# A change to a kernel

A Trainium2 kernel in raw Bass for eight cores. Each change is traced through the code before it is run; then its result is given, and at the end why.

## The inputs

From the reference program:

~~~python
D_MODEL = 1024
BATCH = 4
SEQ = 4096
DEPTH = 1
N_META = 16
CONV_WIDTH = D_MODEL
CONV_KERNEL = 31
POOL_WIDTH = D_MODEL
POOL_WINDOWS = (2, 4, 8, 16)
N_POOL_GROUPS = len(POOL_WINDOWS)
POOL_GROUP_DIM = POOL_WIDTH // N_POOL_GROUPS
N_BRANCHES = 2
D_FF = int(math.ceil(8 * D_MODEL / 3 / 256) * 256)
D_IN = 2 * CONV_WIDTH + POOL_WIDTH + N_BRANCHES * D_MODEL
RMS_EPS = 1e-6
LN_EPS = 1e-5
kernel_name = "hybrid_conv_pool_gated_encoder_block"
def setup_inputs(seed: int = 0) -> dict:
    key = jax.random.key(seed)
    ks = jax.random.split(key, 24)
    f32 = jnp.float32
    L, D = DEPTH, D_MODEL
    def nrm(k, shape, fan_in):
        return jax.random.normal(k, shape, f32) * (fan_in ** -0.5)
    def gain(k, shape):
        return 1.0 + 0.05 * jax.random.normal(k, shape, f32)
    return {
        "x": jax.random.normal(ks[0], (BATCH, SEQ, D), f32),
        "meta_tokens": jax.random.normal(ks[1], (N_META, D), f32),
        "g_mix": gain(ks[2], (L, D)),
        "w_in": nrm(ks[3], (L, D, D_IN), D),
        "b_gate": 0.02 * jax.random.normal(ks[4], (L, N_BRANCHES * D), f32),
        "w_dw": nrm(ks[5], (L, CONV_KERNEL, CONV_WIDTH), CONV_KERNEL),
        "b_dw": 0.02 * jax.random.normal(ks[6], (L, CONV_WIDTH), f32),
        "ln_g": gain(ks[7], (L, CONV_WIDTH)),
        "ln_b": 0.02 * jax.random.normal(ks[8], (L, CONV_WIDTH), f32),
        "w_conv_out": nrm(ks[9], (L, CONV_WIDTH, D), CONV_WIDTH),
        "w_pool": nrm(ks[10], (L, N_POOL_GROUPS, POOL_GROUP_DIM, POOL_GROUP_DIM), POOL_GROUP_DIM),
        "pool_scale": gain(ks[11], (L, POOL_WIDTH)),
        "w_pool_out": nrm(ks[12], (L, POOL_WIDTH, D), POOL_WIDTH),
        "w_o": nrm(ks[13], (L, D, D), D),
        "g_ffn": gain(ks[14], (L, D)),
        "w_ffn_gate": nrm(ks[15], (L, D, D_FF), D),
        "w_ffn_up": nrm(ks[16], (L, D, D_FF), D),
        "w_ffn_down": nrm(ks[17], (L, D_FF, D), D_FF),
        "g_final": gain(ks[18], (D,)),
    }
~~~

## The kernel

This version passes the check below. Parts that the changes do not touch are left out, as marked.

~~~python
import numpy as np
import ml_dtypes
import concourse.bass as bass
import concourse.mybir as mybir
from concourse.bass_utils import run_bass_kernel_spmd
F32 = mybir.dt.float32
BF16 = mybir.dt.bfloat16
ALU = mybir.AluOpType
AF = mybir.ActivationFunctionType
D = 1024
KC = 8
SEQ = 4096
BATCH = 4
NMETA = 16
DFF = 2816
NFC = DFF // 128
NCORES = 8
TOK = 2048
TT = 1024
NT = TOK // TT
NB = 2
HALO = 16
HALF = (TOK + 2 * HALO) // 2
HW = 528
XROWS = TOK + 2 * HALO
WINS = (2, 4, 8, 16)
RMS_EPS = 1e-6
LN_EPS = 1e-5
RING = 16
UNIT = 1024
REPN = 7 * HW + 524
ROWT = 104
NROW = XROWS // ROWT
BLK = 416
NBLK = XROWS // BLK
PC_BGA, PC_BGB, PC_LNG, PC_LNB, PC_PSC, PC_BDW, PC_EPS = 0, 8, 16, 32, 48, 56, 72
PC_COLS = 73
P1_STEPS = """
v3 v3 p6 v3 x2 v3 x2 v3 x2 k0
v4 x2 v4 x2 v4 p7 v4 x2 k1
v4 x2 v5 x2 v5 x2 v5 x2 p4 k2
v5 x2 v5 x2 v6 x4 p5 k3
v6 x2 v6 x2 v6 x2 v6 x2 k4
v7 v7 p2 x1 v7 x2 k5
v7 x2 v7 x1 k6
p3 x3 c7 x3 S1 e7 p0/ T p0/ S2 x2 S3 x2 n0 n1 p1 n2 n3 x4 M n4 n5 n6 n7
""".split()
NSG = 4
PE_VT = (6, 7)
def schedule():
    st = [("gain",), ("chain", 0, 0), ("chain", 0, 1), ("prod", 0, 0)]
    def row(n):
        if n + 2 < NROW:
            st.append(("chain", 0, n + 2))
        st.append(("ut", 0, n))
        if n + 1 < NROW:
            st.append(("prod", 0, n + 1))
    for n in range(4):
        row(n)
    for b in range(NBLK):
        for c, more in ((0, (4,)), (1, (5,)), (2, (6, 7))):
            st.append(("vg", 0, c, b))
            for d in more:
                if 4 * b + d < NROW:
                    row(4 * b + d)
    st += [("vgdone", 0, c) for c in range(3)] + [("upark", 0)]
    blocks, due = {}, []
    def pools(c, k):
        for _ in range(k):
            b = blocks[c] = blocks.get(c, -1) + 1
            st.append(("pool", 0, c, b))
        if b == NBLK - 1:
            due.extend(("pass", 0, c, half, j) for half in range(2) for j in range(c // 2 + 2))
    for s in P1_STEPS:
        k = int(s[1:2] or 0) if s not in ("T", "M") else 0
        if s[0] == "v":
            b = blocks[s] = blocks.get(s, -1) + 1
            st.append(("vg", 0, k, b))
            if b == NBLK - 1:
                st.append(("vgdone", 0, k))
        elif s[0] == "p":
            pools(k, NBLK if len(s) == 2 else 2 if k not in blocks else 3)
        elif s[0] == "x":
            st.extend(due[:k])
            del due[:k]
        elif s[0] == "k":
            st += [("conv", 0, k, 0), ("conv", 0, k, 1)]
        elif s == "M":
            st += [("merge", 0, g) for g in range(4)]
        else:
            st += [{"c": ("conv", 0, k, 0), "e": ("conv", 0, k, 1), "S": ("S%d" % k, 0), "T": ("stats", 0), "n": ("norm", 0, k)}[s[0]]]
    assert not due
    st.append(("S1", 1))
    pairs = [(c, b) for c in range(KC) for b in range(NB)]
    for i in range(NT):
        st += [("gates", i) + p for p in pairs[:NSG]]
        if i == 0:
            st += [("stats", 1), ("S2", 1), ("S3", 1), ("aload", 0, 0), ("aload", 0, 1), ("spark", 1)]
        st += [("po", i) + p for p in pairs[:2]]
        for n, p in enumerate(pairs):
            st.append(("co", i) + p)
            if n + NSG < 16:
                st.append(("gates", i) + pairs[n + NSG])
            if n + 2 < 16:
                st.append(("po", i) + pairs[n + 2])
            if n == 9:
                st += [("xres", i, t) for t in range(3)]
        for s in range(8):
            st.append(("wo", i, s))
            if s:
                st.append(("vchain", i, s - 1))
            if s:
                st.append(("vprod", i, s - 1))
        st += [("vchain", i, 7), ("wodone", i), ("ffn", i, 0, 0), ("ffn", i, 1, 0), ("vt", i, 6), ("vprod", i, 7), ("vt", i, 7),
               ("ffn", i, 0, 1), ("ffn", i, 1, 1)]
        nxt = i + 1 < NT
        if nxt:
            st += [("uload", i + 1), ("sload", 1), ("dload", 1, 0), ("dload", 1, 1)]
        for f in range(2, NFC):
            st += [("ffn", i, f, 0), ("ffn", i, f, 1)]
            if nxt and f % 2 == 1 and f < 19:
                c = (f - 3) // 2
                st.append(("norm", 1, c))
                if c + 2 < KC:
                    st.append(("dload", 1, c + 2))
# ... lines 126 to 130 left out
STEPS = schedule()
def units_of(st):
    k, a = st[0], st[1:]
    if k == "vg":
        return [f"gate{a[1]}", f"val{a[1]}"]
    if k == "co":
        return [f"co{a[1]}"]
    if k == "wo":
        return [f"wo{c}" for c in range(KC)]
    if k == "ffn":
        return [f"fg{a[1]}", f"fu{a[1]}"]
    if k == "down":
        return [f"fd{a[1]}_{t}" for t in range(NFC // 2)]
    names = {"pool": ("pool",), "conv": ("cw",), "gates": ("gA", "gB"), "merge": ("pw", "qw")}.get(k, ())
    return [f"{n}{a[1]}" for n in names]
# ... lines 146 to 172 left out
GROUPS = [g for st in STEPS for g in groups_of(st)]
G = {key: n for n, (key, _) in enumerate(GROUPS)}
ORD = {}
for _key, _stream in GROUPS:
    ORD[_key] = 1 + sum(s == _stream for _, s in GROUPS[:G[_key]])
SEQ_U = []
FREE = {}
# ... lines 180 to 186 left out
TAKE = {k: li for li, k in enumerate(SEQ_U)}
UNITS = list(dict.fromkeys(n for _, n in SEQ_U))
NU = len(UNITS)
SLOW = {(i, f"fd0_{t}"): (NFC // 2) * i + t + 1 for i in range(NT) for t in range(NFC // 2)}
LAST_USE = {}
for _n, _st in enumerate(STEPS):
    for _u in units_of(_st):
        LAST_USE[_st[1], _u] = _n
NORMS = []
SQUARES = []
# ... lines 197 to 208 left out
NI = {k: n for n, k in enumerate(NORMS)}
SI = {k: n for n, k in enumerate(SQUARES)}
VROWS = [k for k in NORMS if k[0] == "v"]
UB = {k: n % 3 for n, k in enumerate(VROWS)}
BY_PE = {k for k in VROWS if k[2] in PE_VT}
TR = {k: 16 * sum(x not in BY_PE and UB[x] == UB[k] for x in VROWS[:n + 1]) for n, k in enumerate(VROWS)}
VG = [st[1:] for st in STEPS if st[0] == "vg"]
POOLS = list(dict.fromkeys(st[2] for st in STEPS if st[0] == "pool"))
PO_N = {c: n for n, c in enumerate(POOLS)}
PASSES = {c: 2 * sum(x // 2 + 1 for x in POOLS[:n]) for n, c in enumerate(POOLS)}
AT = (0, 1, 2, 0, 1, 0, 1, 0)
AT_N = [sum(AT[x] == AT[c] for x in range(c + 1)) for c in range(KC)]
CV = [st[2:] for st in STEPS if st[0] == "conv"]
SUMS = [cv for cv in CV if cv[0]]
XUSES = (3, 3, 2)
def sg_before(a):
    n = VG.index(a)
    return max(0, n - 1)
def build_nc():
    nc = bass.Bass("TRN2", target_bir_lowering=False)
    xe = nc.dram_tensor("xe", [XROWS, D], F32, kind="ExternalInput")
    wst = nc.dram_tensor("wst", [NU, 128, UNIT], F32, kind="ExternalInput")
    wpt_d = nc.dram_tensor("wpt", [128, 4 * 512], F32, kind="ExternalInput")
    pc_d = nc.dram_tensor("pc", [128, PC_COLS], F32, kind="ExternalInput")
    gb_d = nc.dram_tensor("gb", [128, 3 * D], F32, kind="ExternalInput")
    id_d = nc.dram_tensor("ident", [128, 128], BF16, kind="ExternalInput")
    sel_d = nc.dram_tensor("sel", [128, 128], F32, kind="ExternalInput")
    ic_d = nc.dram_tensor("invc", [128, 32], F32, kind="ExternalInput")
    a_d = nc.dram_tensor("a_scr", [NT * KC, 2, 128, HW], BF16, kind="Internal")
    u_d = nc.dram_tensor("u_scr", [128, KC, NB, 512], BF16, kind="Internal")
    m_d = nc.dram_tensor("m_scr", [KC, 128, NB * 512], BF16, kind="Internal")
    n_d = nc.dram_tensor("n_scr", [NT * KC, 128, 1024], BF16, kind="Internal")
    c_d = nc.dram_tensor("c_scr", [KC, 128, 1024], F32, kind="Internal")
    s_d = nc.dram_tensor("s_scr", [2, 128, 512], F32, kind="Internal")
    gm_d = nc.dram_tensor("gm", [1, D], F32, kind="ExternalInput")
    out_d = nc.dram_tensor("out", [TOK, D], F32, kind="ExternalOutput")
    base0 = (nc.sbuf_base + 63) // 64 * 64
    top = nc.sbuf_top
    def alloc_at(name, shape, dt, off):
        return nc.alloc_sbuf_tensor_at(name, list(shape), dt, offset=off)
    class Area:
        def __init__(self, start, end):
            self.cur = start
            self.end = end
        def get(self, name, shape, dt):
            size = int(np.prod(shape[1:])) * mybir.dt.size(dt)
            off = self.cur
            self.cur += (size + 63) // 64 * 64
            assert self.cur <= self.end, (name, self.cur, self.end)
            return alloc_at(name, shape, dt, off)
        def hole(self, size):
            off = self.cur
            self.cur += size
            assert self.cur <= self.end, (size, self.cur, self.end)
            return Area(off, off + size)
# ... lines 264 to 271 left out
    stats = fix.get("stats", [128, len(NORMS), 4], F32)
# ... lines 273 to 291 left out
    x0 = [alloc_at(f"x0_{s}", [128, D], F32, r_d.cur + 4 * D * s) for s in range(8)]
# ... lines 293 to 298 left out
    rep = [r_rep.get(f"rep{i}", [128, 8 * HW], BF16) for i in range(2)]
# ... lines 300 to 320 left out
    sq = r_s.get("sq", [128, 2, 512], F32)
# ... lines 322 to 324 left out
    mean = r_n.get("mean", [128, 512], F32)
    rstd = r_n.get("rstd", [128, 512], F32)
# ... lines 327 to 334 left out
    psum = [nc.alloc_psum_tensor(f"ps{i}", [128, 512], F32) for i in range(8)]
    def bank(key):
        return psum[G[key] % 8]
    def sem(name):
        return nc.alloc_semaphore(name)
    s_mm, s_dt = sem("s_mm"), sem("s_dt")
    s_ev = {name: sem("s_" + name) for name in dict.fromkeys(x for _, x in GROUPS)}
    s_sq, s_me, s_rs, s_nrm = sem("s_sq"), sem("s_me"), sem("s_rs"), sem("s_nrm")
    s_cq, s_acc, s_sum = sem("s_cq"), sem("s_acc"), sem("s_sum")
    s_pass, s_edge, s_m2T, s_mB = (sem("s_" + x) for x in ("pass", "edge", "m2T", "mB"))
    s_const, s_wps = sem("s_const"), sem("s_wps")
    s_mean, s_root, s_rstd, s_sub, s_mul, s_swish = (sem("s_" + x) for x in ("mean", "root", "rstd", "sub", "mul", "swish"))
    s_mg = sem("s_mg")
    d_sp, d_sl = sem("d_sp"), sem("d_sl")
    d_cp = [sem(f"d_cp{i}") for i in range(2)]
    d_cl = [sem(f"d_cl{i}") for i in range(2)]
    d_gm = sem("d_gm")
# ... lines 352 to 356 left out
    d_x0 = [sem(f"d_x0{i}") for i in range(8)]
    d_out = [sem(f"d_out{i}") for i in range(8)]
    d_as = [[sem(f"d_as{i}{b}") for b in range(3)] for i in range(NT)]
    d_rep = [sem(f"d_rep{i}") for i in range(2)]
    d_n = [[sem(f"d_n{i}{c}") for c in range(KC)] for i in range(NT)]
    d_act = [sem(f"d_act{o}") for o in range(2)]
    d_up, d_ub, d_m2 = sem("d_up"), sem("d_ub"), sem("d_m2")
    d_mp = [sem(f"d_mp{i}") for i in range(2)]
    d_tr = [sem(f"d_tr{i}") for i in range(3)]
    def wt(i, name):
        return ring[TAKE[i, name] % RING]
    def pcc(col, c):
        return pc[:, col + c:col + c + 1]
    def conv_out(c, hf):
        return dB[c % 2] if hf else d_sb[:, c, :, :]
    def ln_in(i, c):
        return (lb[c % 2][:], lbh[c % 2][:]) if i else (d_sb[:, c, :, :], ash[:, c, :, :])
    def added(c, hf):
        return 2 * (SUMS.index((c, hf)) + 1)
    def stat(key):
        n = NI[key]
        return [stats[:, n, k:k + 1] for k in range(4)]
    def norm_rows(key):
        return ROWT if key[0] == "u" else 128
    def tensor_program(e):
        def begin(key):
            g = G[key]
            if g >= 8:
                before, stream = GROUPS[g - 8]
                e.wait_ge(s_ev[stream], ORD[before])
            return psum[g % 8]
        def have(i, name):
            li = TAKE[i, name]
            e.wait_ge(d_w[li % RING], 16 * (li // RING + 1))
            return ring[li % RING]
        def mm8(out, w, rhs_of):
            for k in range(KC):
                m = e.matmul(out, lhsT=w[:, k * 128:(k + 1) * 128], rhs=rhs_of(k), start=(k == 0), stop=(k == KC - 1))
            return m
        u2 = uT[:].rearrange("p k a m -> p k (a m)")
        for st in STEPS:
# ... lines 398 to 410 left out
            elif kind == "vg":
                c, b = st[2], st[3]
                e.wait_ge(s_ev["ut"], 4 * b + 4)
                for name in ("gate", "val"):
                    w = have(i, f"{name}{c}")
                    o = begin((name,) + st[1:])
                    mm8(o[:, 0:BLK], w, lambda k: u2[:, k, b * BLK:(b + 1) * BLK]).then_inc(s_mm, 1)
            elif kind == "gain":
                e.wait_ge(s_const, 2)
                e.wait_ge(d_gm, 16)
                for h in range(2):
# ... lines 422 to 425 left out
                w = have(i, f"pool{c}")
                o = begin(st)
                mm8(o[:, 0:BLK], w, lambda k: u2[:, k, b * BLK:(b + 1) * BLK]).then_inc(s_mm, 1)
            elif kind == "conv":
                c, n = st[2], st[3]
                w = have(i, f"cw{c}")
                e.wait_ge(d_rep[n], 32 * (c + 1))
                for r in range(2):
                    o = begin(("conv", i, c, n, r))
                    for q in range(4):
                        for j in range(4):
                            g = 4 * r + j
                            m = e.matmul(o[32 * j:32 * j + 32, :], lhsT=w[:, (4 * g + q) * 32:(4 * g + q) * 32 + 32],
# ... lines 439 to 497 left out
            elif kind == "ffn":
                f, b = st[2], st[3]
                if f == 0:
                    for s in range(4 * b, 4 * b + 4):
                        if s in PE_VT:
                            e.wait_ge(s_ev["vt"], ORD["vt", i, s])
                        else:
                            e.wait_ge(d_tr[UB["v", i, s]], TR["v", i, s])
# ... lines 506 to 509 left out
            elif kind == "down":
                h, q = st[2], st[3]
                if h == 0:
                    e.wait_ge(s_ev["fT"], ORD["fu", i, NFC - 1, q])
                tiles = range(4 * q, 4 * q + 4)
                def part(s, o, t):
                    w = have(i, f"fd{h}_{t}") if q == 0 and s == 0 else wt(i, f"fd{h}_{t}")
                    for j in range(2):
                        m = e.matmul(o[:], lhsT=fT[:, 2 * t + j, s * 128:(s + 1) * 128], rhs=w[:, j * 512:(j + 1) * 512],
                                     start=(t == 0 and j == 0), stop=(t == NFC // 2 - 1 and j == 1))
                    return m
# ... lines 521 to 530 left out
                            m = part(s, o, t)
                            if t == NFC // 2 - 1:
                                m.then_inc(s_mm, 1)
                            elif (h, q, s) == (0, 1, 7):
                                m.then_inc(s_dt, 1)
    def scalar_program(e):
        def square(key, src, n, acc, scratch):
            if SI[key] > 0:
                e.wait_ge(s_sq, SI[key])
            e.activation(out=scratch, in_=src, func=AF.Square, scale=1.0 / 32.0, accum_out=acc[0:n, :]).then_inc(s_sq, 1)
        for st in STEPS:
            kind, i = st[0], st[1] if len(st) > 1 else 0
            if kind == "gain":
                for h in range(2):
                    e.wait_ge(s_mm, G["gain", h] + 1)
                    e.activation(out=gb[:, 0, h * 512:(h + 1) * 512], in_=bank(("gain", h))[:], func=AF.Copy).then_inc(s_ev["gain"], 1)
            elif kind == "chain":
                idx = st[2]
                e.wait_ge(d_x0[idx % 8], 16 * (idx // 8 + 1))
                square(("u", i, idx), x0[idx % 8][0:ROWT, :], ROWT, stat(("u", i, idx))[0], sqj0[0:ROWT, :])
            elif kind == "upark":
                e.wait_ge(d_wpt, 16)
                e.wait_ge(d_pc, 16)
                for g in range(4):
                    for ee in range(2):
                        x = e.activation(out=wps[:, g, ee * 256:ee * 256 + 256], in_=wpt[:, g, ee * 256:ee * 256 + 256],
                                         func=AF.Copy, scale=pcc(PC_PSC, 2 * g + ee))
                    x.then_inc(s_wps, 1)
                e.activation(out=hbg[:], in_=pc[:, PC_BGA:PC_BGA + 16], func=AF.Copy, scale=0.5).then_inc(s_wps, 1)
            elif kind == "vchain":
                s = st[2]
                e.wait_ge(s_ev["wo"], ORD["wo", i, s, 1])
                square(("v", i, s), h1[s][:], 128, stat(("v", i, s))[0], sqj[:])
            elif kind in ("ut", "vt"):
# ... lines 565 to 568 left out
                src3 = bank(st).bitcast(BF16)[:].rearrange("p (k c) -> p k c", k=KC)[:, :, 0:n]
                e.activation(out=dst[:, :, c0:c0 + n], in_=src3, func=AF.Copy).then_inc(s_ev[kind], 1)
            elif kind == "vg":
                key = ("gate",) + st[1:]
# ... lines 573 to 575 left out
                e.activation(out=sg[VG.index(st[1:]) % 2][:], in_=bank(key)[:, 0:BLK], func=AF.Tanh,
                             scale=0.5).then_inc(s_ev["sg"], 1)
            elif kind == "pool":
                c, b = st[2], st[3]
# ... lines 580 to 583 left out
                e.wait_ge(s_mm, G[st] + 1)
                e.activation(out=p2[:, b * BLK:(b + 1) * BLK], in_=bank(st)[:, 0:BLK], func=AF.Copy).then_inc(s_ev["psb"], 1)
            elif kind == "conv":
                c, hf = st[2], st[3]
# ... lines 588 to 593 left out
                for r in range(2):
                    key = ("conv", i, c, hf, r)
                    e.wait_ge(s_mm, G[key] + 1)
                    e.activation(out=conv_out(c, hf)[:, r, :], in_=bank(key)[:], func=AF.Identity, bias=pcc(PC_BDW, 2 * c + r),
                                 scale=0.5).then_inc(s_ev["dv"], 1)
                if c == 0:
                    dst = acc_qB if hf else acc_q
# ... lines 601 to 604 left out
                e.wait_ge(s_ev["dv"], ORD["conv", i, c, hf, 1])
                e.activation(out=dst[:], in_=conv_out(c, hf)[:] if hf else conv_out(c, hf), func=AF.Square).then_inc(s_cq, 1)
            elif kind == "merge":
                g = st[2]
                for k2 in range(2):
                    for h in range(2):
                        key = ("merge", i, g, k2, h)
                        e.wait_ge(s_mm, G[key] + 1)
                        e.activation(out=wm[:, 2 * g + k2, h * 512:(h + 1) * 512], in_=bank(key)[:],
                                     func=AF.Copy).then_inc(s_ev["wm"], 1)
            elif kind == "stats":
                key = ("st", i, 0)
                e.wait_ge(s_acc, added(KC - 1, i))
                if i:
                    e.wait_ge(s_mul, KC)
                e.wait_ge(s_mm, G[key] + 1)
                e.activation(out=mean[:], in_=bank(key)[:], func=AF.Copy, scale=1.0 / D).then_inc(s_mean, 1)
                e.activation(out=rstd[:], in_=bank(key)[:], func=AF.Square, scale=1.0 / D).then_inc(s_ev["msq"], 1)
            elif kind == "S2":
                e.wait_ge(s_ev["var"], i + 1)
                e.activation(out=rstd[:], in_=rstd[:], func=AF.Sqrt, bias=pcc(PC_EPS, 0), scale=1.0).then_inc(s_root, 1)
            elif kind == "norm":
                c = st[2]
                e.wait_ge(s_mul, KC * i + c + 1)
                src, dst = ln_in(i, c)
                for r in range(2):
                    e.activation(out=dst[:, r, 0:512], in_=src[:, r, :], func=AF.Silu, bias=pcc(PC_LNB, 2 * c + r),
                                 scale=pcc(PC_LNG, 2 * c + r)).then_inc(s_swish, 1)
            elif kind == "gates":
                c, b = st[2], st[3]
                n = 2 * c + b
                if n == 0:
                    e.wait_ge(s_wps, 5)
                    if i == 0:
                        e.wait_ge(s_ev["aT"], len(VG))
                        for half in range(2):
                            for k in range(2):
                                e.wait_ge(d_as[half][k], 16 * AT.count(k))
                        for k in range(2):
                            e.wait_ge(d_mp[k], 64)
                    else:
                        e.wait_ge(s_ev["fT"], ORD["fu", i - 1, NFC - 1, 1])
                if n >= NSG:
                    e.wait_ge(s_mg, 16 * i + n - NSG + 1)
                for ab in range(2):
                    key = ("g",) + st[1:] + (ab,)
                    e.wait_ge(s_mm, G[key] + 1)
                    e.activation(out=(sgA, sgB)[ab][n % NSG][:], in_=bank(key)[:], func=AF.Tanh,
                                 bias=hbg[:, 8 * ab + c:8 * ab + c + 1], scale=0.5).then_inc(s_ev["gt"], 1)
            elif kind == "ffn":
                key = ("fg",) + st[1:]
# ... lines 656 to 658 left out
                e.wait_ge(s_mm, G[key] + 1)
                e.activation(out=sgf[(n - 1) % 3][:], in_=bank(key)[:], func=AF.Silu).then_inc(s_ev["sgf"], 1)
            elif kind == "down":
                h, q = st[2], st[3]
# ... lines 663 to 665 left out
    def vector_program(e):
        def mean_eps(key):
            n = norm_rows(key)
            ms, rs, me, _ = stat(key)
            e.wait_ge(s_sq, SI[key] + 1)
            e.tensor_scalar(out=me[0:n, :], in0=ms[0:n, :], scalar1=RMS_EPS, scalar2=None, op0=ALU.add).then_inc(s_me, 1)
        def product(key, src, dst, n, g_ap):
            rs = stat(key)[1]
            e.wait_ge(s_rs, NI[key] + 1)
            return e.scalar_tensor_tensor(out=dst, in0=src, scalar=rs[0:n, :], in1=g_ap, op0=ALU.mult, op1=ALU.mult)
        for st in STEPS:
# ... lines 677 to 725 left out
            elif kind == "pass":
# ... lines 727 to 755 left out
                else:
# ... lines 757 to 762 left out
                    if n >= 2:
                        e.wait_ge(d_mp[n % 2], 16 * (n // 2))
                    e.scalar_tensor_tensor(out=mb[n % 2][:], in0=sums, scalar=1.0 / w, in1=psb[:, :, 520:1032],
                                           op0=ALU.mult, op1=ALU.subtract).then_inc(s_edge, 1)
# ... lines 767 to 774 left out
                e.wait_ge(s_acc, added(KC - 1, i))
                for acc in (acc_sB, acc_qB) if i else (acc_s, acc_q):
                    e.tensor_tensor(out=acc[:, 0, :], in0=acc[:, 0, :], in1=acc[:, 1, :], op=ALU.add).then_inc(s_sum, 1)
            elif kind == "S2":
                e.wait_ge(s_ev["msq"], i + 1)
                e.wait_ge(s_mm, G["st", i, 1] + 1)
                e.scalar_tensor_tensor(out=rstd[:], in0=bank(("st", i, 1))[:], scalar=1.0 / D, in1=rstd[:],
                                       op0=ALU.mult, op1=ALU.subtract).then_inc(s_ev["var"], 1)
            elif kind == "S3":
                e.wait_ge(s_root, i + 1)
                e.reciprocal(out=rstd[:], in_=rstd[:]).then_inc(s_rstd, 1)
            elif kind == "norm":
                c = st[2]
                n = KC * i + c + 1
                mn, rs = (meanB, rstdB) if i else (mean, rstd)
                if i:
                    if c == 0:
                        e.wait_ge(d_sl, 32)
                    e.wait_ge(d_cl[c % 2], 16 * (c // 2 + 1))
                elif c == 0:
                    e.wait_ge(s_mean, 1)
                    e.wait_ge(s_rstd, 1)
                    e.wait_ge(s_cq, CV.index((KC - 1, 0)) + 1)
                t = ln_in(i, c)[0]
                e.tensor_tensor(out=t, in0=t, in1=mn[:].unsqueeze(1).to_broadcast([128, 2, 512]), op=ALU.subtract).then_inc(s_sub, 1)
                e.wait_ge(s_sub, n)
                e.tensor_tensor(out=t, in0=t, in1=rs[:].unsqueeze(1).to_broadcast([128, 2, 512]), op=ALU.mult).then_inc(s_mul, 1)
            elif kind == "po":
                n = 2 * st[2] + st[3]
                t = sgB[n % NSG][:]
                e.wait_ge(s_ev["gt"], ORD[("g",) + st[1:] + (1,)])
                e.wait_ge(s_mm, G[st] + 1)
                e.scalar_tensor_tensor(out=t, in0=t, scalar=1.0, in1=bank(st)[:], op0=ALU.add, op1=ALU.mult).then_inc(s_ev["po"], 1)
            elif kind == "co":
                c, b = st[2], st[3]
# ... lines 810 to 813 left out
                e.scalar_tensor_tensor(out=ta, in0=ta, scalar=1.0, in1=bank(st)[:], op0=ALU.add,
                                       op1=ALU.mult).then_inc(s_ev["co"], 1)
                e.wait_ge(s_ev["po"], ORD[("po",) + st[1:]])
                e.wait_ge(s_ev["co"], ORD[st])
                e.tensor_tensor(out=mT[i][:, c, b * 512:(b + 1) * 512], in0=ta, in1=tb, op=ALU.add).then_inc(s_mg, 1)
# ... lines 819 to 829 left out
                    e.wait_ge(s_mm, G[key] + 1)
                    e.scalar_tensor_tensor(out=h1[s][:, hs], in0=bank(key)[:], scalar=0.5, in1=xt[i][s % 3][:, hs],
                                           op0=ALU.mult, op1=ALU.add).then_inc(s_ev["wo"], 1)
            elif kind == "ffn":
                f, b = st[2], st[3]
                key = ("fu",) + st[1:]
                e.wait_ge(s_ev["sgf"], ORD[("fg",) + st[1:]])
                e.wait_ge(s_mm, G[key] + 1)
                e.tensor_tensor(out=fT[:, f, b * 512:(b + 1) * 512], in0=bank(key)[:], in1=sgf[(ORD[key] - 1) % 3][:],
                                op=ALU.mult).then_inc(s_ev["fT"], 1)
            elif kind == "down":
                h, q = st[2], st[3]
                tiles = range(4 * q, 4 * q + 4)
                def add(s):
                    ho = h1[s][:, h * 512:(h + 1) * 512]
                    key = ("down", i, h, s)
                    if h == 0:
                        e.wait_ge(s_sq, SI["v", i, s] + 1)
                        e.wait_ge(s_nrm, NI["v", i, s] + 1)
                    e.wait_ge(s_mm, G[key] + 1)
                    e.tensor_tensor(out=ho, in0=bank(key)[:], in1=ho, op=ALU.add).then_inc(s_ev["dn"], 1)
                def both(s):
                    ms, _, me, mt = stat(("f", i, s))
                    e.wait_ge(s_sq, SI["f", i, s, 1] + 1)
                    e.scalar_tensor_tensor(out=me, in0=ms, scalar=RMS_EPS, in1=mt, op0=ALU.add, op1=ALU.add).then_inc(s_me, 1)
                def last(s):
                    if i == 0 and s == 0:
                        e.wait_ge(d_gb[2], 16)
                    for p in range(2):
                        ho = h1[s][:, p * 512:(p + 1) * 512]
                        x = product(("f", i, s), ho, ho, 128, gb[:, 0, p * 512:(p + 1) * 512])
                        x.then_inc(s_nrm if p else s_fp, 1)
# ... lines 862 to 876 left out
    def gpsimd_program(e):
        todo = [0]
        def weights(k):
            for li in range(todo[0], min(todo[0] + k, len(SEQ_U))):
                if li >= RING:
                    before = SEQ_U[li - RING]
                    if before in SLOW and not before[1].endswith(f"_{NFC // 2 - 1}"):
                        e.wait_ge(s_dt, SLOW[before] - before[0])
                    else:
                        e.wait_ge(s_mm, FREE[before])
                e.dma_start(out=ring[li % RING][:], in_=wst.ap()[UNITS.index(SEQ_U[li][1])]).then_inc(d_w[li % RING], 16)
            todo[0] = min(todo[0] + k, len(SEQ_U))
        def power(key):
            n = norm_rows(key)
            _, rs, me, _ = stat(key)
            e.wait_ge(s_me, NI[key] + 1)
            e.tensor_tensor(out=rs[0:n, :], in0=me[0:n, :], in1=nhalf[0:n, 0:1], op=ALU.pow).then_inc(s_rs, 1)
        e.memset(ones[:], 1.0).then_inc(s_const, 1)
        e.memset(nhalf[:], -0.5).then_inc(s_const, 1)
        weights(2)
        e.wait_ge(s_const, 2)
        for n, st in enumerate(STEPS):
            kind, i = st[0], st[1] if len(st) > 1 else 0
            if kind == "chain":
                power(("u", i, st[2]))
                if st[2] in (0, 2, 6, 9, 12, 15, 18):
                    weights(2)
            elif kind == "vchain":
                power(("v", i, st[2]))
            elif kind == "down" and st[2] == 1:
                for s in range(4 * st[3], 4 * st[3] + 4):
                    power(("f", i, s))
            weights(sum(LAST_USE[st[1], u] == n for u in units_of(st)))
    def sync_program(e):
        def x_load(idx):
            if idx >= 8:
                e.wait_ge(s_nrm, NI["u", 0, idx - 8] + 1)
            if idx >= 4:
                e.wait_ge(d_x0[(idx - 4) % 8], 16 * ((idx - 4) // 8 + 1))
            r = ROWT * idx
            src = bass.AP(xe, (r // HALF + 2 * (r % HALF)) * D, [[2 * D, ROWT], [1, D]])
            e.dma_start(out=x0[idx % 8][0:ROWT, :], in_=src).then_inc(d_x0[idx % 8], 16)
        def res_load(i, s):
            if s >= 3:
                e.wait_ge(s_ev["wo"], ORD["wo", i, s - 3, 1])
            elif i:
                e.wait_ge(s_mm, G["down", i - 1, 1, 7] + 1)
            else:
                e.wait_ge(s_ev["var"], NT)
            r0 = i * TT + HALO + s // 4 + 256 * (s % 4)
            e.dma_start(out=xt[i][s % 3][:], in_=bass.AP(xe, r0 * D, [[2 * D, 128], [1, D]])).then_inc(d_xt[s % 3], 16)
        def store_a(c):
            e.wait_ge(s_ev["aT"], max(ORD["val", 0, c, b] for b in range(NBLK)))
            for half in range(2):
                e.dma_start(out=a_d.ap()[KC * half + c].rearrange("a p m -> p a m"),
                            in_=aT[AT[c]][:, :, 512 * half:512 * half + HW]).then_inc(d_as[half][AT[c]], 16)
        def load_rep(c, hf):
            if c:
                e.wait_ge(s_mm, G["conv", 0, c - 1, hf, 1] + 1)
            e.wait_ge(d_as[hf][AT[c]], 16 * AT_N[c])
            for a in range(2):
                src = bass.AP(a_d, ((KC * hf + c) * 2 + a) * 128 * HW + 1 - a, [[8 * HW, 16], [1, 4], [1, REPN]])
                e.dma_start(out=rep[hf][64 * a:64 * a + 64, 0:REPN], in_=src).then_inc(d_rep[hf], 16)
        e.dma_start(out=grow[:], in_=gm_d.ap()).then_inc(d_gm, 16)
        x_load(0)
        e.dma_start(out=ident[:], in_=id_d.ap()).then_inc(d_id, 16)
        for idx in range(1, NROW):
            x_load(idx)
        e.dma_start(out=pc[:], in_=pc_d.ap()).then_inc(d_pc, 16)
        e.dma_start(out=wpt[:], in_=wpt_d.ap().rearrange("p (g c) -> p g c", g=4)).then_inc(d_wpt, 16)
        e.dma_start(out=sel[:], in_=sel_d.ap()).then_inc(d_sel, 16)
        e.dma_start(out=invc[:], in_=ic_d.ap().rearrange("p (g o c) -> p g o c", g=4, o=2)).then_inc(d_ic, 16)
        for st in STEPS:
            kind, i = st[0], st[1] if len(st) > 1 else 0
# ... lines 951 to 955 left out
            elif kind == "upark":
                e.wait_ge(s_ev["ut"], NROW)
                e.dma_start(out=u_d.ap(), in_=uT[:, :, :, 520:1032]).then_inc(d_up, 16)
            elif kind == "conv":
                c, hf = st[2], st[3]
                if c + 1 < KC:
                    load_rep(c + 1, hf)
                if hf:
                    e.wait_ge(s_ev["dv"], ORD["conv", i, c, hf, 1])
                    e.dma_start(out=c_d.ap()[c].rearrange("p (r m) -> p r m", r=2), in_=dB[c % 2][:]).then_inc(d_cp[c % 2], 16)
            elif kind == "pass" and st[3] == 1 and st[4] == st[2] // 2 + 1:
                n = PO_N[st[2]]
                e.wait_ge(s_mB, n + 1)
                e.dma_start(out=m_d.ap()[st[2]], in_=mb[n % 2][:].rearrange("p o m -> p (o m)")).then_inc(d_mp[n % 2], 16)
            elif kind == "norm":
                c = st[2]
                e.wait_ge(s_swish, 2 * (KC * i + c + 1))
                e.dma_start(out=n_d.ap()[KC * i + c].rearrange("p (r m) -> p r m", r=2),
                            in_=ln_in(i, c)[1][:, :, 0:512]).then_inc(d_n[i][c], 16)
            elif kind == "spark":
                e.wait_ge(s_mean, 2)
                e.dma_start(out=s_d.ap()[0], in_=mean[:]).then_inc(d_sp, 16)
                e.wait_ge(s_rstd, 2)
                e.dma_start(out=s_d.ap()[1], in_=rstd[:]).then_inc(d_sp, 16)
                for k in (1, 2):
                    e.dma_start(out=gb[:, k % 2, :], in_=gb_d.ap()[:, k * D:(k + 1) * D]).then_inc(d_gb[k], 16)
            elif kind == "sload":
                e.wait_ge(s_ev["wo"], ORD["wo", 0, 7, 1])
                e.wait_ge(d_sp, 32)
                e.dma_start(out=meanB[:], in_=s_d.ap()[0]).then_inc(d_sl, 16)
                e.dma_start(out=rstdB[:], in_=s_d.ap()[1]).then_inc(d_sl, 16)
            elif kind == "dload":
                c = st[2]
                if c >= 2:
                    e.wait_ge(d_n[1][c - 2], 16)
                else:
                    e.wait_ge(d_cp[c], 64)
                e.dma_start(out=lb[c % 2][:], in_=c_d.ap()[c].rearrange("p (r m) -> p r m", r=2)).then_inc(d_cl[c % 2], 16)
            elif kind == "aload":
                o = st[2]
# ... lines 996 to 1001 left out
                for c in range(KC):
                    e.wait_ge(d_n[i][c], 16)
                    src = bass.AP(n_d, (KC * i + c) * 131072 + 16384 * o, [[512, 32], [32768, 4], [1, 512]])
                    e.dma_start(out=actT[i][:, c, o, :], in_=src).then_inc(d_act[o], 16)
            elif kind == "uload":
                e.wait_ge(s_mm, G["wo", i - 1, 7, 1] + 1)
                e.wait_ge(d_up, 16)
                e.dma_start(out=uB[:], in_=u_d.ap()).then_inc(d_ub, 16)
            elif kind == "mload":
                e.wait_ge(s_mm, G["fu", i - 1, NFC - 1, 1] + 1)
                for k in range(2):
                    e.wait_ge(d_mp[k], 64)
# ... lines 1014 to 1039 left out
def _weight_units(inputs):
    f32 = np.float32
    def sl(w, c0):
        return np.asarray(w, f32)[0][:, c0:c0 + 128].reshape(KC, 128, 128).transpose(1, 0, 2).reshape(128, UNIT)
# ... lines 1044 to 1046 left out
    wst = np.zeros((NU, 128, UNIT), f32)
    for n, name in enumerate(UNITS):
        key = name.rstrip("0123456789")
# ... lines 1050 to 1054 left out
        idx = int(name[len(key):])
        if key in ("pw", "qw"):
# ... lines 1057 to 1060 left out
        elif key == "cw":
# ... lines 1062 to 1066 left out
                    for q in range(4):
                        for o in range(2):
                            k = 2 * (4 * q + sh) + (2 - a) - o - 1
                            if 0 <= k < 31:
                                for g in range(8):
                                    m[a, ch, sh, g, q, o, ch] = taps[k, :, g]
            wst[n] = m.reshape(128, UNIT)
        else:
            w, c0 = where[key]
            wst[n] = sl(inputs[w], c0 + 128 * idx)
    return wst
def _host_inputs(inputs):
    f32 = np.float32
    x = np.asarray(inputs["x"], f32)
    meta = np.asarray(inputs["meta_tokens"], f32)
    def fm(v):
        return np.ascontiguousarray(np.asarray(v, f32).reshape(KC, 128).T)
# ... lines 1084 to 1100 left out
    T = SEQ + NMETA
    shared = {"wst": _weight_units(inputs), "gm": np.ascontiguousarray(gb[0:1, 0:D]), "pc": pc, "gb": gb, "ident": ident, "sel": sel.reshape(128, 128),
              "wpt": np.ascontiguousarray(wpt)}
    maps = []
    for core in range(NCORES):
        b, half = core // 2, core % 2
        xe = np.zeros((XROWS, D), f32)
# ... lines 1108 to 1125 left out
_NC_CACHE = {}
def kernel(**inputs):
    maps = _host_inputs(inputs)
    if "nc" not in _NC_CACHE:
        _NC_CACHE["nc"] = build_nc()
    nc = _NC_CACHE["nc"]
    res = run_bass_kernel_spmd(nc, maps, core_ids=list(range(NCORES)))
    out = np.empty((BATCH, SEQ, D), np.float32)
    for core in range(NCORES):
        b, half = core // 2, core % 2
        out[b, half * TOK:(half + 1) * TOK] = res.results[core]["out"]
    return out
~~~

## The check

Each version is built for the chip and then run in the instruction-level simulator with its race detector on. The run must end, and the outputs must be finite and agree with the reference within bounds. A version can fail by a data race, a semaphore race, a deadlock, NaN or inf, wrong values, a read of memory that it has not written, or a refusal by the build. The simulator fills memory that was never written with NaN and refuses most reads of bytes that still belong to an earlier tile. The race detector takes semaphore waits and drains, with what follows from them, as order. Queue order serves between TensorE's matmuls and transposes, except in the row-tile case below; on another engine it does not order a compute instruction's write after an earlier compute instruction's read, whatever the distance. It also counts as data races, when nothing orders them, two engines on one PSUM bank and 32-partition quadrant, reads included; two matmuls from different row tiles of one tiling mode into one bank and quadrant; and two Pool instructions in which different Q7 cores both read or both write the same 16 partitions, the cores being counted from each operand's start partition. A wait on an engine's compute instruction covers its earlier compute instructions. Most reads of SBUF or PSUM bytes last written under another tensor's name are refused, padding included.

## Change 1, to the kernel above

~~~diff
--- before.py
+++ after.py
@@ -36,34 +36,38 @@
 PC_BGA, PC_BGB, PC_LNG, PC_LNB, PC_PSC, PC_BDW, PC_EPS = 0, 8, 16, 32, 48, 56, 72
 PC_COLS = 73
 P1_STEPS = """
-v3 v3 p6 v3 x2 v3 x2 v3 x2 k0
-v4 x2 v4 x2 v4 p7 v4 x2 k1
-v4 x2 v5 x2 v5 x2 v5 x2 p4 k2
-v5 x2 v5 x2 v6 x4 p5 k3
-v6 x2 v6 x2 v6 x2 v6 x2 k4
-v7 v7 p2 x1 v7 x2 k5
-v7 x2 v7 x1 k6
-p3 x3 c7 x3 S1 e7 p0/ T p0/ S2 x2 S3 x2 n0 n1 p1 n2 n3 x4 M n4 n5 n6 n7
+v3 v3 y p6 v3 x2 v3 x2 v3 x2 k0
+v4 x2 v4 x2 y v4 p7 v4 x2 k1
+v4 x2 v5 x2 y v5 x2 v5 x2 p4 k2
+v5 x2 v5 x2 y v6 x4 p5 k3
+v6 x2 v6 x2 y v6 x2 v6 x2 k4
+v7 v7 p2 x1 y v7 x2 k5
+v7 x2 y v7 x1 k6
+p3 y x3 c7 S1 x3 e7 p0/ T p0/ Z1 S2 S3 Z Z2 n0 n1 M n2 n3 x4 g0 g1 g2 n4 n5 p1 n6 n7 Z3 x4
 """.split()
 NSG = 4
 PE_VT = (6, 7)
 def schedule():
-    st = [("gain",), ("chain", 0, 0), ("chain", 0, 1), ("prod", 0, 0)]
+    st = [("gain",), ("chain", 0, 0), ("chain", 0, 1), ("chain", 0, 2), ("prod", 0, 0), ("prod", 0, 1)]
     def row(n):
+        if n + 3 < NROW:
+            st.append(("chain", 0, n + 3))
+        st.append(("ut", 0, n))
         if n + 2 < NROW:
-            st.append(("chain", 0, n + 2))
-        st.append(("ut", 0, n))
-        if n + 1 < NROW:
-            st.append(("prod", 0, n + 1))
+            st.append(("prod", 0, n + 2))
     for n in range(4):
         row(n)
     for b in range(NBLK):
-        for c, more in ((0, (4,)), (1, (5,)), (2, (6, 7))):
+        for c, more in ((0, (4, 5)), (1, (6, 7)), (2, ())):
             st.append(("vg", 0, c, b))
+            if b == NBLK - 1:
+                st.append(("vgdone", 0, c))
             for d in more:
                 if 4 * b + d < NROW:
                     row(4 * b + d)
-    st += [("vgdone", 0, c) for c in range(3)] + [("upark", 0)]
+    st.append(("maps", 0))
+    pairs = [(c, b) for c in range(KC) for b in range(NB)]
+    copies = [(c, hf) for c in range(KC) for hf in range(2)]
     blocks, due = {}, []
     def pools(c, k):
         for _ in range(k):
@@ -72,7 +76,7 @@
         if b == NBLK - 1:
             due.extend(("pass", 0, c, half, j) for half in range(2) for j in range(c // 2 + 2))
     for s in P1_STEPS:
-        k = int(s[1:2] or 0) if s not in ("T", "M") else 0
+        k = int(s[1:2] or 0)
         if s[0] == "v":
             b = blocks[s] = blocks.get(s, -1) + 1
             st.append(("vg", 0, k, b))
@@ -83,26 +87,29 @@
         elif s[0] == "x":
             st.extend(due[:k])
             del due[:k]
+        elif s == "y":
+            st += [("copy", 0) + copies.pop(0) for _ in range(2)]
+        elif s[0] == "Z":
+            st.append((f"S{k}" if k else "stats", 1))
+        elif s[0] == "g":
+            st.append(("gates", 0) + pairs[k])
         elif s[0] == "k":
             st += [("conv", 0, k, 0), ("conv", 0, k, 1)]
         elif s == "M":
             st += [("merge", 0, g) for g in range(4)]
         else:
             st += [{"c": ("conv", 0, k, 0), "e": ("conv", 0, k, 1), "S": ("S%d" % k, 0), "T": ("stats", 0), "n": ("norm", 0, k)}[s[0]]]
-    assert not due
-    st.append(("S1", 1))
-    pairs = [(c, b) for c in range(KC) for b in range(NB)]
+    assert not due and not copies
     for i in range(NT):
-        st += [("gates", i) + p for p in pairs[:NSG]]
+        st += [("gates", i) + p for p in pairs[(0 if i else 3):NSG]]
         if i == 0:
-            st += [("stats", 1), ("S2", 1), ("S3", 1), ("aload", 0, 0), ("aload", 0, 1), ("spark", 1)]
-        st += [("po", i) + p for p in pairs[:2]]
+            st += [("aload", 0, 0), ("aload", 0, 1), ("spark", 1), ("upark", 0)]
+        st += [("po", i) + p for p in pairs[:NSG]]
         for n, p in enumerate(pairs):
             st.append(("co", i) + p)
             if n + NSG < 16:
                 st.append(("gates", i) + pairs[n + NSG])
-            if n + 2 < 16:
-                st.append(("po", i) + pairs[n + 2])
+                st.append(("po", i) + pairs[n + NSG])
             if n == 9:
                 st += [("xres", i, t) for t in range(3)]
         for s in range(8):
@@ -111,12 +118,12 @@
                 st.append(("vchain", i, s - 1))
             if s:
                 st.append(("vprod", i, s - 1))
-        st += [("vchain", i, 7), ("wodone", i), ("ffn", i, 0, 0), ("ffn", i, 1, 0), ("vt", i, 6), ("vprod", i, 7), ("vt", i, 7),
-               ("ffn", i, 0, 1), ("ffn", i, 1, 1)]
+        st += [("vchain", i, 7), ("vprod", i, 7), ("wodone", i), ("ffn", i, 0, 0), ("vt", i, 6), ("ffn", i, 1, 0), ("vt", i, 7),
+               ("ffn", i, 2, 0), ("ffn", i, 0, 1), ("ffn", i, 1, 1), ("ffn", i, 2, 1)]
         nxt = i + 1 < NT
         if nxt:
             st += [("uload", i + 1), ("sload", 1), ("dload", 1, 0), ("dload", 1, 1)]
-        for f in range(2, NFC):
+        for f in range(3, NFC):
             st += [("ffn", i, f, 0), ("ffn", i, f, 1)]
             if nxt and f % 2 == 1 and f < 19:
                 c = (f - 3) // 2
@@ -342,6 +349,7 @@
     s_sq, s_me, s_rs, s_nrm = sem("s_sq"), sem("s_me"), sem("s_rs"), sem("s_nrm")
     s_cq, s_acc, s_sum = sem("s_cq"), sem("s_acc"), sem("s_sum")
     s_pass, s_edge, s_m2T, s_mB = (sem("s_" + x) for x in ("pass", "edge", "m2T", "mB"))
+    s_cpy = sem("s_cpy")
     s_const, s_wps = sem("s_const"), sem("s_wps")
     s_mean, s_root, s_rstd, s_sub, s_mul, s_swish = (sem("s_" + x) for x in ("mean", "root", "rstd", "sub", "mul", "swish"))
     s_mg = sem("s_mg")
@@ -429,7 +437,7 @@
             elif kind == "conv":
                 c, n = st[2], st[3]
                 w = have(i, f"cw{c}")
-                e.wait_ge(d_rep[n], 32 * (c + 1))
+                e.wait_ge(s_cpy, CV.index((c, n)) + 1)
                 for r in range(2):
                     o = begin(("conv", i, c, n, r))
                     for q in range(4):
@@ -534,6 +542,7 @@
                             elif (h, q, s) == (0, 1, 7):
                                 m.then_inc(s_dt, 1)
     def scalar_program(e):
+        e.preload_act_table(AF.Silu)
         def square(key, src, n, acc, scratch):
             if SI[key] > 0:
                 e.wait_ge(s_sq, SI[key])
@@ -548,7 +557,7 @@
                 idx = st[2]
                 e.wait_ge(d_x0[idx % 8], 16 * (idx // 8 + 1))
                 square(("u", i, idx), x0[idx % 8][0:ROWT, :], ROWT, stat(("u", i, idx))[0], sqj0[0:ROWT, :])
-            elif kind == "upark":
+            elif kind == "maps":
                 e.wait_ge(d_wpt, 16)
                 e.wait_ge(d_pc, 16)
                 for g in range(4):
@@ -615,14 +624,18 @@
             elif kind == "stats":
                 key = ("st", i, 0)
                 e.wait_ge(s_acc, added(KC - 1, i))
-                if i:
-                    e.wait_ge(s_mul, KC)
                 e.wait_ge(s_mm, G[key] + 1)
-                e.activation(out=mean[:], in_=bank(key)[:], func=AF.Copy, scale=1.0 / D).then_inc(s_mean, 1)
-                e.activation(out=rstd[:], in_=bank(key)[:], func=AF.Square, scale=1.0 / D).then_inc(s_ev["msq"], 1)
+                mn, rs = (sq[:, 0, :], sq[:, 1, :]) if i else (mean[:], rstd[:])
+                e.activation(out=mn, in_=bank(key)[:], func=AF.Copy, scale=1.0 / D).then_inc(s_mean, 1)
+                e.activation(out=rs, in_=bank(key)[:], func=AF.Square, scale=1.0 / D).then_inc(s_ev["msq"], 1)
             elif kind == "S2":
                 e.wait_ge(s_ev["var"], i + 1)
-                e.activation(out=rstd[:], in_=rstd[:], func=AF.Sqrt, bias=pcc(PC_EPS, 0), scale=1.0).then_inc(s_root, 1)
+                rs = sq[:, 1, :] if i else rstd[:]
+                if i == 0:
+                    e.preload_act_table(AF.Sqrt)
+                e.activation(out=rs, in_=rs, func=AF.Sqrt, bias=pcc(PC_EPS, 0), scale=1.0).then_inc(s_root, 1)
+                if i:
+                    e.preload_act_table(AF.Silu)
             elif kind == "norm":
                 c = st[2]
                 e.wait_ge(s_mul, KC * i + c + 1)
@@ -778,11 +791,13 @@
             elif kind == "S2":
                 e.wait_ge(s_ev["msq"], i + 1)
                 e.wait_ge(s_mm, G["st", i, 1] + 1)
-                e.scalar_tensor_tensor(out=rstd[:], in0=bank(("st", i, 1))[:], scalar=1.0 / D, in1=rstd[:],
+                rs = sq[:, 1, :] if i else rstd[:]
+                e.scalar_tensor_tensor(out=rs, in0=bank(("st", i, 1))[:], scalar=1.0 / D, in1=rs,
                                        op0=ALU.mult, op1=ALU.subtract).then_inc(s_ev["var"], 1)
             elif kind == "S3":
                 e.wait_ge(s_root, i + 1)
-                e.reciprocal(out=rstd[:], in_=rstd[:]).then_inc(s_rstd, 1)
+                rs = sq[:, 1, :] if i else rstd[:]
+                e.reciprocal(out=rs, in_=rs).then_inc(s_rstd, 1)
             elif kind == "norm":
                 c = st[2]
                 n = KC * i + c + 1
@@ -833,6 +848,8 @@
             elif kind == "ffn":
                 f, b = st[2], st[3]
                 key = ("fu",) + st[1:]
+                if i == 0 and f == 0 and b == 0:
+                    e.wait_ge(d_up, 16)
                 e.wait_ge(s_ev["sgf"], ORD[("fg",) + st[1:]])
                 e.wait_ge(s_mm, G[key] + 1)
                 e.tensor_tensor(out=fT[:, f, b * 512:(b + 1) * 512], in0=bank(key)[:], in1=sgf[(ORD[key] - 1) % 3][:],
@@ -893,20 +910,26 @@
             e.tensor_tensor(out=rs[0:n, :], in0=me[0:n, :], in1=nhalf[0:n, 0:1], op=ALU.pow).then_inc(s_rs, 1)
         e.memset(ones[:], 1.0).then_inc(s_const, 1)
         e.memset(nhalf[:], -0.5).then_inc(s_const, 1)
+        e.wait_ge(s_const, 2)
+        e.wait_ge(d_x0[1], 16)
         weights(2)
-        e.wait_ge(s_const, 2)
         for n, st in enumerate(STEPS):
             kind, i = st[0], st[1] if len(st) > 1 else 0
             if kind == "chain":
                 power(("u", i, st[2]))
-                if st[2] in (0, 2, 6, 9, 12, 15, 18):
+                if st[2] in (1, 3, 6, 8, 10, 12, 14):
                     weights(2)
+            elif kind == "copy":
+                c, hf = st[2], st[3]
+                e.wait_ge(d_rep[hf], 32 * (c + 1))
+                e.tensor_copy(out=rep[hf][64:128, 0:REPN], in_=rep[hf][0:64, 2:REPN + 2]).then_inc(s_cpy, 1)
             elif kind == "vchain":
                 power(("v", i, st[2]))
             elif kind == "down" and st[2] == 1:
                 for s in range(4 * st[3], 4 * st[3] + 4):
                     power(("f", i, s))
-            weights(sum(LAST_USE[st[1], u] == n for u in units_of(st)))
+            while RING <= todo[0] < len(SEQ_U) and LAST_USE[SEQ_U[todo[0] - RING]] <= n:
+                weights(1)
     def sync_program(e):
         def x_load(idx):
             if idx >= 8:
@@ -914,15 +937,16 @@
             if idx >= 4:
                 e.wait_ge(d_x0[(idx - 4) % 8], 16 * ((idx - 4) // 8 + 1))
             r = ROWT * idx
-            src = bass.AP(xe, (r // HALF + 2 * (r % HALF)) * D, [[2 * D, ROWT], [1, D]])
-            e.dma_start(out=x0[idx % 8][0:ROWT, :], in_=src).then_inc(d_x0[idx % 8], 16)
+            src = bass.AP(xe, (r // HALF + 2 * (r % HALF)) * D, [[2 * D, ROWT], [512, 2], [1, 512]])
+            dst = x0[idx % 8][0:ROWT, :].rearrange("p (h n) -> p h n", h=2)
+            e.dma_start(out=dst, in_=src).then_inc(d_x0[idx % 8], 16)
         def res_load(i, s):
             if s >= 3:
                 e.wait_ge(s_ev["wo"], ORD["wo", i, s - 3, 1])
             elif i:
                 e.wait_ge(s_mm, G["down", i - 1, 1, 7] + 1)
             else:
-                e.wait_ge(s_ev["var"], NT)
+                e.wait_ge(d_sp, 32)
             r0 = i * TT + HALO + s // 4 + 256 * (s % 4)
             e.dma_start(out=xt[i][s % 3][:], in_=bass.AP(xe, r0 * D, [[2 * D, 128], [1, D]])).then_inc(d_xt[s % 3], 16)
         def store_a(c):
@@ -935,8 +959,8 @@
                 e.wait_ge(s_mm, G["conv", 0, c - 1, hf, 1] + 1)
             e.wait_ge(d_as[hf][AT[c]], 16 * AT_N[c])
             for a in range(2):
-                src = bass.AP(a_d, ((KC * hf + c) * 2 + a) * 128 * HW + 1 - a, [[8 * HW, 16], [1, 4], [1, REPN]])
-                e.dma_start(out=rep[hf][64 * a:64 * a + 64, 0:REPN], in_=src).then_inc(d_rep[hf], 16)
+                src = bass.AP(a_d, ((KC * hf + c) * 2 + a) * 128 * HW + 1 - a, [[1, 2], [8 * HW, 16], [1, REPN + 2]])
+                e.dma_start(out=rep[hf][32 * a:32 * a + 32, 0:REPN + 2], in_=src).then_inc(d_rep[hf], 16)
         e.dma_start(out=grow[:], in_=gm_d.ap()).then_inc(d_gm, 16)
         x_load(0)
         e.dma_start(out=ident[:], in_=id_d.ap()).then_inc(d_id, 16)
@@ -974,9 +998,9 @@
                             in_=ln_in(i, c)[1][:, :, 0:512]).then_inc(d_n[i][c], 16)
             elif kind == "spark":
                 e.wait_ge(s_mean, 2)
-                e.dma_start(out=s_d.ap()[0], in_=mean[:]).then_inc(d_sp, 16)
+                e.dma_start(out=s_d.ap()[0], in_=sq[:, 0, :]).then_inc(d_sp, 16)
                 e.wait_ge(s_rstd, 2)
-                e.dma_start(out=s_d.ap()[1], in_=rstd[:]).then_inc(d_sp, 16)
+                e.dma_start(out=s_d.ap()[1], in_=sq[:, 1, :]).then_inc(d_sp, 16)
                 for k in (1, 2):
                     e.dma_start(out=gb[:, k % 2, :], in_=gb_d.ap()[:, k * D:(k + 1) * D]).then_inc(d_gb[k], 16)
             elif kind == "sload":
@@ -1070,7 +1094,7 @@
                             if 0 <= k < 31:
                                 for g in range(8):
                                     m[a, ch, sh, g, q, o, ch] = taps[k, :, g]
-            wst[n] = m.reshape(128, UNIT)
+            wst[n] = m.reshape(2, 16, 2, 2, UNIT).transpose(2, 0, 3, 1, 4).reshape(128, UNIT)
         else:
             w, c0 = where[key]
             wst[n] = sl(inputs[w], c0 + 128 * idx)
~~~

### Trace

1. The hunks, in the diff's order.
 - `P1_STEPS`: adds `y` (two `copy` steps each), `Z*` (the steps S1, stats, S2, S3 of half 1) and `g0 g1 g2` (gates of half 0). `p1` moves behind `g2`, and its `x4` goes to the end.
 - `schedule()`: chains run three rows ahead, `vgdone` enters the block loop, `maps` takes the scalar work of `upark`, and `upark` goes behind `spark`. `po` runs NSG ahead, and the start of the ffn is reordered.
 - New semaphore `s_cpy`. The conv matmuls wait on it instead of `d_rep`.
 - Scalar: `preload_act_table` calls are added. The half-1 mean and rstd go to `sq`. The wait on `s_mul` goes.
 - Vector: S2 and S3 use `sq` for half 1. The first ffn step waits on `d_up`.
 - Pool: a wait on `d_x0[1]`, other chain numbers for weights, `tensor_copy` in `rep`, and a loop that issues weights.
 - Sync: `x_load` in two halves, `res_load` on `d_sp`, `load_rep` into partitions 0-63, `spark` from `sq`.
 - Host: the rows of `cw` are permuted.

2. Rep load bounds. REPN is 7*528+524 = 4220, so a row is 4222 elements, and `rep` has 4224. For a=0 the last source index in a 128*528 = 67584 block is 1 + 1 + 15*4224 + 4221 = 67583, the last element. For a=1 it is one lower. Both stay inside. The first dim `[1, 2]` with `[8*HW, 16]` gives 32 rows, which is the size of the destination slice `32 * a:32 * a + 32`.

3. The copy. `rep[hf][64:128, 0:REPN]` from `rep[hf][0:64, 2:REPN + 2]` is SBUF to SBUF with 64 partitions on each side, legal on Pool. Its source columns end at 4222, inside what the load wrote. Does it read before both loads land? `e.wait_ge(d_rep[hf], 32 * (c + 1))` needs both 16s. Does it overwrite what conv c-1 still reads? `load_rep` waits on `s_mm` of `("conv", 0, c - 1, hf, 1)`, and the copy follows that load. Does the next load overwrite what a copy still reads? That load follows conv c, which waits on `s_cpy`. The copies run (0,0), (0,1), (1,0) up to (7,1), and CV has the same order (k0 to k6, then c7, e7), so `CV.index((c, n)) + 1` names the right copy. This closes.

4. Permutation of `cw`. A row index (a, ch, sh) with 2, 16, 4 becomes `reshape(2, 16, 2, 2, UNIT)`, sh = 2*s1+s0, transposed to (s1, a, s0, ch). Partition 64*s1 + 32*a + 16*s0 + ch holds shift 2*s1+s0. The load puts s0 in the outer `[1, 2]` and ch in 16, with a at 32*a. The copy adds 2 elements for s1. The two agree.

5. First weights. Two before the loop plus seven chains of two make 16 = RING. Chains 1, 3, 6, 8, 10, 12, 14 all exist, since NROW = 2080/104 = 20. The later loop asks for the last use of the unit 16 places back to be at or before n. cw0 to cw2 have indices 9, 13 and 17 by first use, and the unit 16 places before 17 is val0, whose last use is well past. Nothing here starves conv before its copy.

6. The early wait `d_x0[1] >= 16` on Pool. Load 1 on sync waits for nothing. Load 9, the next increment, needs `s_nrm` of row 1, which needs a power that follows this wait on Pool. This closes.

7. Half-1 statistics in `sq`. Lines around the square of conv are partly left out. Scalar `stats` waits for `added(KC - 1, i)`, the last sum of that half, before it writes `sq`. `spark` reads after `s_mean` 2 and `s_rstd` 2, and `res_load` waits for `d_sp` 32, both DMAs. What else lies over `sq` or `uT` is in left-out allocation lines. The `d_up` wait before fT shows one alias guarded.

8. Rows run ahead. vg of block b waits for `s_ev["ut"]` at 4*b + 4. Rows 0-3 precede block 0, and each block issues rows 4b+4 to 4b+7, so block 1 finds 8 and block 4 finds 20. The product buffers and their waits are left out.

9. Expansion of the last line of `P1_STEPS`. `p3` puts 2*(1+2) = 6 passes in `due`, emptied by `x3` and `x3`. `p0/` twice gives 2+3 blocks and then 4 passes, taken by the `x4` in front of `g0`. `p1` (5 blocks) adds 2*(0+2) = 4 passes, taken by the last `x4`. `assert not due` holds. So the order is: passes of pool 0, gates (0,0), (0,1), (1,0), n4, n5, the five pool-1 blocks, n6, n7, Z3, the four passes of pool 1.

10. What does `g0` wait for on scalar? It is `("gates", 0, 0, 0)`, so n = 2*0+0 = 0 and i = 0. The untouched code takes the branch with `s_wps` 5, `s_ev["aT"]` at len(VG), the `d_as` counts, and
 `for k in range(2): e.wait_ge(d_mp[k], 64)`.
 `s_wps` comes from `maps`, earlier. All vg steps are earlier too, and each `d_as` count comes from the stores. `d_mp` remains.

11. Who raises `d_mp`? Sync does so in a `pass` step with half 1 and the last j, once per pool: `.then_inc(d_mp[n % 2], 16)` with n = PO_N. POOLS order is 6, 7, 4, 5, 2, 3, 0, 1. `d_mp[0]` gets 16 from pools 6, 4, 2, 0, total 64. `d_mp[1]` gets 16 from 7, 5, 3, 1, total 64. Without pool 1, `d_mp[1]` stands at 48.

12. Can pool 1 be parked while scalar stands at `g0`? Its psum goes to `p2` by `e.activation(out=p2[...], in_=bank(st)...)`, a scalar instruction of the `pool` step, later in the same scalar program than `g0`. Scalar cannot reach it. The pass lines are partly left out, but `mb` is formed from `psb`, which depends on that output, and sync waits on `s_mB` 8 before the park.

13. Is there a second way round, through PE? PE can pass `g0` without scalar until banks run out. Six gate groups (two keys per step) and then pool-1 blocks: the third block is eight groups after the first gate group, and `begin` waits for `s_ev["gt"]` of that group, raised by the stalled scalar. PE stops as well, so the cycle is tighter still.

14. Was the old order free of this? There `p1` and the `x4` that holds its passes came before `M` and all gates, so 64 could arrive. The moved `p1` and unchanged wait now contradict each other. Later waits of 64 (`mload`) come after the passes.

15. Weighing. Scalar waits at the first gates step for `d_mp[1]` 64, of which the last 16 needs pool 1's evacuation, behind it on scalar. This holds on every schedule. The rep copies, the bounds and the `sq` reuse close on printed lines, and the aliases that are left out could only matter later. The forecast is a deadlock, met before any output is stored.

Verdict before the run: it deadlocks (chance of passing: 3 in 100).

### Result

The version deadlocked.

~~~text
DeadlockException: Deadlock detected!
simulate(): machine quiescent with 5 timeline(s) still parked — deadlock:
  Core 0: ACT waits for SP, SP waits for ACT.
  Core 0: ACT is stuck at I-7029 (EventSemaphore, just before kernel.py:665): d_mp1 (Sem220) is 48 and must be >= 64. SP I-9952 (DMACopy, kernel.py:993) would add 16, but comes 9 instructions after I-9943, where SP is stuck.
  Core 0: SP is stuck at I-9943 (EventSemaphore, just before kernel.py:997): s_swish (Sem138) is 8 and must be >= 10. ACT I-7043 (Activation, kernel.py:644) would add 1, but comes 14 instructions after I-7029, where ACT is stuck; 23 more instructions would add to it.
  Core 0: PE is stuck at I-2273 (EventSemaphore, just before kernel.py:402): s_gt (Sem111) is 0 and must be >= 1. ACT I-7031 (Activation, kernel.py:665) would add 1, but comes 2 instructions after I-7029, where ACT is stuck; 63 more instructions would add to it.
  Core 0: PL is stuck at I-9341 (EventSemaphore, just before kernel.py:904): s_mm (Sem100) is 197 and must be >= 202. PE I-2281 (Matmult, kernel.py:402) would add 1, but comes 8 instructions after I-2273, where PE is stuck; 368 more instructions would add to it.
  Core 0: DVE is stuck at I-8183 (EventSemaphore, just before kernel.py:761): s_psb (Sem106) is 35 and must be >= 40. ACT I-7051 (Activation, kernel.py:594) would add 1, but comes 22 instructions after I-7029, where ACT is stuck; 4 more instructions would add to it.
~~~

## Trying a fix

Steps 10 to 13 found this: ACT waits at `g0` for `d_mp1` 64 with 48 reached, and the last 16 needs `s_psb` 40, where DVE stands at 35. Its five increments follow `g0` on ACT. Pool 1 and its passes belong before the gates.

~~~diff
--- before.py
+++ after.py
@@ -44,5 +44,5 @@
 v7 v7 p2 x1 y v7 x2 k5
 v7 x2 y v7 x1 k6
-p3 y x3 c7 S1 x3 e7 p0/ T p0/ Z1 S2 S3 Z Z2 n0 n1 M n2 n3 x4 g0 g1 g2 n4 n5 p1 n6 n7 Z3 x4
+p3 y x3 c7 S1 x3 e7 p0/ T p0/ Z1 S2 S3 Z Z2 n0 n1 M n2 n3 x4 p1 x4 g0 g1 g2 n4 n5 n6 n7 Z3
 """.split()
 NSG = 4
~~~

Pool 1's five copies and four passes now precede `g0`, and its park precedes norm 4 on SP, so `d_mp1` reaches 64 with nothing behind ACT needed. Both `x4` entries find four passes, and the gates still run among the norms. Bank and weight orders are recomputed. The risk is a second fault later, likely an alias of `uT` or `sq` in the left-out allocation, since `upark` runs late. Passing is somewhat more likely than not. Chance of passing: 66 in 100.

The patched version passed the check.

The run confirms that the cycle is gone and that no second fault stood behind it in this check; the patched version was not run on a chip. The patch cures the fault by order alone. It gives up the change's place for `p1` between n5 and n6, so no gate precedes pool 1's blocks any more. Moving `g0 g1 g2` behind the last `x4` would also put the gates behind the park; that order was not run. The forecast's aliases of `uT` and `sq` were guesses at left-out lines.

## Why change 1 failed

The rule comes from the code, and the message confirms it: a wait on ACT cannot need a count that depends on a later ACT instruction. Before the change, `p1` and its passes came before `M` and every gate, and that order alone protected the wait. A chip would hang too: the debugging page of the Trainium skill names unsatisfiable semaphore waits as a cause of hangs. Not run on a chip.

The trace in hindsight. Steps 10 to 12 decided it and hold: the count in the first gates step needs pool 1's evacuation, behind the wait on ACT. Step 13 named the PE stall, which the message bears out. The trace did not name the edge that closes the cycle in the message's summary, SP waiting for ACT: SP stands at n4's store, with `s_swish` at 8 of 2*5 = 10, before it reaches the last park. Step 15 is wrong that the left-out aliases could only matter later: the half-1 statistics write `sq` at `Z`, before `g0`. Step 5 rested on `SEQ_U` lines that are left out, and steps 7 and 8 on allocations and product waits left out. The patched version settles within this check, not on a chip, the doubts about the `sq` reuse, the rep copy and the rows run ahead.

To carry over. When a schedule moves a producer's steps behind a consumer's, list each wait in the consumer's branch, with its full count, and check that no part of the count depends on an instruction that the same engine issues later. Check the stores between them on the queue that raises the count as well.
